# A change to a kernel

A Trainium2 kernel in raw Bass for eight cores. Each change is traced through the code before it is run; then its result is given, and at the end why.

## The inputs

From the reference program:

~~~python
D_MODEL = 1024
BATCH = 8
SEQ = 2048
DEPTH = 2
N_MIXERS = 4
GROUP_WIDTH = D_MODEL // N_MIXERS
D_MIX = N_MIXERS * GROUP_WIDTH
CONV_WIDTH = 31
POOL_WINDOWS = (2, 4, 8, 16)
POOL_GROUP = GROUP_WIDTH // len(POOL_WINDOWS)
SGU_HEADS = 4
SGU_HEAD_DIM = GROUP_WIDTH // SGU_HEADS
SGU_CHUNK = 128
ATT_HEADS = 4
HEAD_DIM = GROUP_WIDTH // ATT_HEADS
KV_DIM = HEAD_DIM
ROPE_DIM = HEAD_DIM // 4
ROPE_THETA = 500000.0
CMP_BLOCK = 32
CMP_STRIDE = 16
SLC_BLOCK = 64
N_SELECT = 8
N_LOCAL = 2
WINDOW = 512
Q_BLOCK = 128
N_BRANCH = 3
D_FF = 4 * D_MODEL
NORM_EPS = 1e-6
NEG_INF = -1e30
FORCE_SCORE = 1e9
IN_WIDTHS = (GROUP_WIDTH, GROUP_WIDTH, GROUP_WIDTH, GROUP_WIDTH, GROUP_WIDTH, ATT_HEADS * HEAD_DIM, KV_DIM, KV_DIM, KV_DIM, KV_DIM, KV_DIM, KV_DIM, ATT_HEADS * N_BRANCH)
D_IN = 5 * GROUP_WIDTH + ATT_HEADS * HEAD_DIM + 6 * KV_DIM + ATT_HEADS * N_BRANCH
def setup_inputs(seed: int = 0) -> dict:
    key = jax.random.key(seed)
    keys = iter(jax.random.split(key, 32))
    f32 = jnp.float32
    L = DEPTH
    def nrm(shape, scale):
        return jax.random.normal(next(keys), shape, f32) * scale
    def gain(shape):
        return 1.0 + nrm(shape, 0.05)
    x = jax.random.normal(next(keys), (BATCH, SEQ, D_MODEL), f32)
    positions = jnp.arange(SEQ, dtype=jnp.int32)[None, :] + jax.random.randint(next(keys), (BATCH, 1), 0, 4096, dtype=jnp.int32)
    return {
        'x': x,
        'positions': positions,
        'pre_mix_norm': gain((L, D_MODEL)),
        'post_mix_norm': gain((L, D_MODEL)),
        'pre_ffn_norm': gain((L, D_MODEL)),
        'post_ffn_norm': gain((L, D_MODEL)),
        'w_in': nrm((L, D_MODEL, D_IN), D_MODEL ** -0.5),
        'conv_w': nrm((L, CONV_WIDTH, GROUP_WIDTH), CONV_WIDTH ** -0.5),
        'conv_b': nrm((L, GROUP_WIDTH), 0.02),
        'conv_ln_g': gain((L, GROUP_WIDTH)),
        'conv_ln_b': nrm((L, GROUP_WIDTH), 0.02),
        'pool_w': nrm((L, len(POOL_WINDOWS), POOL_GROUP, POOL_GROUP), POOL_GROUP ** -0.5),
        'pool_scale': 1.0 + nrm((L, GROUP_WIDTH), 0.1),
        'sgu_ln_g': gain((L, GROUP_WIDTH)),
        'sgu_ln_b': nrm((L, GROUP_WIDTH), 0.02),
        'sgu_w': nrm((L, SGU_HEADS, SGU_CHUNK, SGU_CHUNK), SGU_CHUNK ** -0.5),
        'sgu_b': 1.0 + nrm((L, SGU_HEADS, SGU_CHUNK), 0.05),
        'cmp_k_pe': nrm((L, CMP_BLOCK, KV_DIM), 0.1),
        'cmp_k_w1': nrm((L, CMP_BLOCK * KV_DIM, KV_DIM), (CMP_BLOCK * KV_DIM) ** -0.5),
        'cmp_k_w2': nrm((L, KV_DIM, KV_DIM), KV_DIM ** -0.5),
        'cmp_v_pe': nrm((L, CMP_BLOCK, KV_DIM), 0.1),
        'cmp_v_w1': nrm((L, CMP_BLOCK * KV_DIM, KV_DIM), (CMP_BLOCK * KV_DIM) ** -0.5),
        'cmp_v_w2': nrm((L, KV_DIM, KV_DIM), KV_DIM ** -0.5),
        'w_out': nrm((L, D_MIX, D_MODEL), D_MIX ** -0.5),
        'ffn_w1': nrm((L, D_MODEL, D_FF), D_MODEL ** -0.5),
        'ffn_w2': nrm((L, D_FF, D_MODEL), D_FF ** -0.5),
    }
~~~

## The kernel

This version passes the check below. Parts that the changes do not touch are left out, as marked.

~~~python
import math
import numpy as np
from contextlib import ExitStack
import concourse.bass as bass
import concourse.mybir as mybir
from concourse.bass_utils import run_bass_kernel_spmd
F32 = mybir.dt.float32
BF16 = mybir.dt.bfloat16
I32 = mybir.dt.int32
AF = mybir.ActivationFunctionType
ALU = mybir.AluOpType
AX = mybir.AxisListType
S = 2048
D = 1024
NG = 4
DIN = 1932
DFF = 4096
L = 2
NU = L * NG
# ... lines 20 to 30 left out
    def inc(self, *event):
        self.count += self.by
        self.values[event] = self.count
        return self.sem, self.by
    def at(self, *event):
        return self.sem, self.values.get(event, self.by)
# ... lines 37 to 40 left out
        self.engine = engine
        self.seen = {}
    def wait_ge(self, sem, value):
        if self.seen.get(id(sem), 0) < value:
            self.seen[id(sem)] = value
            self.engine.wait_ge(sem, value)
# ... lines 47 to 54 left out
def host_consts():
# ... lines 56 to 70 left out
    sel = np.where(forced, 1e9, np.where(fut, -1e9, 0.0))
    c["c_sel"] = sel.reshape(16, 128, 32).transpose(1, 0, 2).reshape(128, 512).astype(np.float32)
# ... lines 73 to 93 left out
PIECES = [("A", 3), ("A", 3), ("B", 3), ("B", 3), ("feat", 1), ("feat", 3), ("feat", 5), ("feat", 7), ("feat", 8),
# ... lines 95 to 100 left out
N1_SQ = (2, 6, 11, 15)
N1_GUESS = 19
N1_SCALE = (24, 27, 29, 31)
CONV_AT = (20, 24, 27)
def steps_of(g):
    out = []
    i0 = 4 * g
    for br in (1, 0):
        for hp in range(2):
            for kt in range(0 if br == 0 else max(0, i0 - 4), i0 + 4):
                for h in (2 * hp, 2 * hp + 1):
                    out.append((br, hp, h, kt, max(kt, i0), i0 + 3 if br == 0 else min(kt + 4, i0 + 3)))
    return out
STEPS = [steps_of(g) for g in range(NG)]
FIRST = [sum(len(STEPS[v % NG]) for v in range(u)) for u in range(NU + 1)]
# ... lines 116 to 119 left out
class Plan:
    def __init__(self, rows):
        t = 0.0
        self.begin, self.end = {}, {}
        for name, cost in rows:
# ... lines 125 to 131 left out
def together(*threads):
    heads = [[next(t), t] for t in threads]
    while heads:
        head = min(heads, key=lambda h: h[0])
        yield head[0]
        try:
            head[0] = next(head[1])
        except StopIteration:
            heads.remove(head)
# ... lines 141 to 147 stand in the diff
    rows += first_middle() if u == 0 else middle()
# ... lines 149 to 169 stand in the diff
FFN = Plan([(None, 4.0)] + [(("w1", n), 1.73) for n in range(32)] + [(("w2", n), 0.865) for n in range(64)])
def joined(p):
    q = MIX[1].begin
    knots = [(0.0, mt(0, "s", 8)), (q["B", 0], mt(0, "s", 32)), (q["feat", 4], mt(0, "out", 2)), (q["feat", 5], mt(0, "out", 7, 2)),
# ... lines 174 to 177 left out
def mt(u, name, k, after=0):
    p = MIX[u].end[name, k] if after else MIX[u].begin[name, k]
    return (joined(p) if u == 1 else u - 0.12 + p) + 1e-4 * after
def nt(u, k, after=0):
    return mt(u - 1, "s", k, after)
def ft(v, name, k, after=0):
# ... lines 184 to 190 stand in the diff
    nc = bass.Bass("TRN2", target_bir_lowering=False, dynamic_dma_scratch_size=4096)
    def din(name, shape, dt=F32):
        return nc.dram_tensor(name, list(shape), dt, kind="ExternalInput").ap()
# ... lines 194 to 200 left out
    with ExitStack() as st:
# ... lines 202 to 205 left out
        def dma_signal(name):
            return signal(name, 16)
        ps = st.enter_context(nc.psum_tensor("ps", [128, 8, 512], F32))
# ... lines 209 to 211 left out
        hT = sb("hT", [128, 8, 512], BF16)
        hT2 = sb("hT2", [128, 8, 512], BF16)
# ... lines 214 to 220 left out
        RG = sb("RG", [128, 8 * 540], BF16)
        gT = sb("gT", [128, 2, 544], BF16)
# ... lines 223 to 235 left out
        tmpA = sb("tmpA", [128, 4, 528])
# ... lines 237 to 276 left out
        G = RG[:].rearrange("p (c t) -> p c t", c=8)
# ... lines 278 to 281 left out
        itmp = tmpA[:, 2, 0:512].rearrange("p (h t j) -> p h t j", h=4, t=4)
# ... lines 283 to 287 left out
        def conv_sums(u):
            return (PTflat[:, 0:2048] if u else fTflat[:, 24 * 512:28 * 512]).rearrange("p (n t) -> p n t", n=4)
        def ffn_in(u):
            return (hT[:].rearrange("p c t -> p (c t)") if u else fTflat[:, 24 * 512:32 * 512]).rearrange("p (i d) -> p i d", i=4)
# ... lines 292 to 313 left out
        xm_in = [dma_signal(f"xm_in{n}") for n in range(4)]
        xf_in = [dma_signal(f"xf_in{n}") for n in range(4)]
        x1_out = [dma_signal(f"x1_out{n}") for n in range(4)]
# ... lines 317 to 322 stand in the diff
        pe_qk = signal("pe_qk")
        pe_cmp = signal("pe_cmp")
        pe_cq = signal("pe_cq")
# ... lines 326 to 340 left out
        act_hT = signal("act_hT")
# ... lines 342 to 346 left out
        act_conv = signal("act_conv")
# ... lines 348 to 358 left out
        dve_hT = signal("dve_hT")
# ... lines 360 to 367 left out
        dve_conv = signal("dve_conv")
# ... lines 369 to 383 left out
        def second(v):
            if v < NU - 1:
                return [divmod(n, 4) for n in range(64)]
            return [divmod(n, 4) for n in range(36)] + [(j, ti) for ti in range(4) for j in range(9, 16)]
        T, A, V, G_ = nc.tensor, nc.scalar, nc.vector, nc.gpsimd
        def rows(u, i):
# ... lines 390 to 401 left out
        def user(u, k):
            if early(u, k):
                return (0, k - 6) if k >= 10 else None
            n = turn(u, k) - NWM
# ... lines 406 to 411 stand in the diff
                q.wait_ge(*pe_conv.at(u - 1, 1))
                q.wait_ge(*dve_conv.at(u - 1, "out"))
                q.wait_ge(*pe_ot.at(u - 1))
        def sync_program():
            q = Queue(nc.sync)
            dma = nc.sync.dma_start
            def load_x(u, i, what):
                if what == "n1":
# ... lines 420 to 424 left out
                elif u < NU - 1:
# ... lines 426 to 431 left out
                dma(out=xm[:, i, :], in_=src[rows(u, i), :]).then_inc(*xm_in[i].inc(what, u))
            def mixer():
                yield -1.0
                dma(out=posi[:], in_=pos_d).then_inc(*pos_in.inc())
                for i in range(4):
                    load_x(0, i, "n1")
                yield mt(0, "B", 0)
                for i in range(4):
                    load_x(1, i, "n1")
                for u in range(NU):
                    g = u % NG
                    for ch in range(2):
                        yield mt(u, "feat", 2 * ch + 1, 3)
                        wait_copy(q, u, ch)
                        for s in range(4):
                            for b in range(2):
                                dma(out=G[32 * s:32 * s + 32, 4 * ch + b, :], in_=gT[32 * b:32 * b + 32, ch, s:s + 540]).then_inc(*gcopy[ch].inc(u))
                    if u == 0:
                        dma(out=bc[:].rearrange("p a c -> p (a c)"), in_=P["sgu_ln"][0].partition_broadcast(128)).then_inc(*bc_in.inc(0))
                    if 0 < u < NU - 1:
                        yield mt(u, "cq", 0)
                        for i in range(4):
                            load_x(u + 1, i, "n1")
# ... lines 455 to 458 left out
                    if u == NG - 1:
                        yield mt(u, "sel", 0, 6)
# ... lines 461 to 465 left out
                    if u:
                        yield from tail(u)
                    if u == NG - 1:
                        dma(out=gpost[:, 0, :], in_=P["post"][1, 0].partition_broadcast(128)).then_inc(*post_in[0].inc(1))
            def tail(u):
                for i in range(4):
                    yield mt(u, "out", 2 * i + 1, 6)
                    q.wait_ge(*dve_x.at(u, i))
                    dma(out=x1_d[u // NG, rows(u, i), :], in_=xm[:, i, :]).then_inc(*x1_out[i].inc(u))
            def feed():
                for v in range(NU):
                    for i in range(4):
                        yield ft(v, "w2", 8 + 4 * i)
# ... lines 479 to 481 left out
                        dma(out=xf[:, i, :], in_=x1_d[v // NG, rows(v, i), :]).then_inc(*xf_in[i].inc(v))
            def finish():
                for v in range(NU):
                    for i in range(4):
# ... lines 486 to 488 left out
                        dma(out=dst[rows(v, i), :], in_=xf[:, i, :]).then_inc(*x2_out[i].inc(v))
                    if v == NG - 1:
                        dma(out=gpost[:, 1, :], in_=P["post"][1, 1].partition_broadcast(128)).then_inc(*post_in[1].inc(1))
            merged(mixer(), tail(0), feed(), finish())
# ... lines 493 to 495 left out
        def pool_program():
            q = Queue(nc.gpsimd)
            dma = nc.gpsimd.dma_start
            def load_wm(u, k):
                l = u // NG
                if user(u, k) is not None:
# ... lines 502 to 505 left out
                    elif name == "feat":
# ... lines 507 to 525 left out
            def wm_time(u, k):
# ... lines 527 to 530 left out
                if u == 1 and k < NWM:
                    return mt(0, "cp", 3, 3)
# ... lines 533 to 551 left out
                    G_.tensor_scalar(t, t, -0.5, 1.5, op0=ALU.mult, op1=ALU.add).then_inc(*pool_step.inc())
                    q.wait_ge(*pool_step.last())
                    G_.tensor_tensor(y, y, t, op=ALU.mult).then_inc(*(pool_step.inc() if k < 2 else pool_ln.inc(*name)))
# ... lines 555 to 561 stand in the diff
                    load_wm(0, k)
                q.wait_ge(*dve_const.at("zeros"))
                dma(out=kslc[64:96, :], in_=C["c_ebig"]).then_inc(*mask_in.inc())
# ... lines 565 to 569 left out
                layer(0)
                yield from together(*[work(u) for u in range(NU)])
            def work(u):
# ... lines 573 to 579 stand in the diff
                    todo.append(("n1", 0, nt(u + 1, N1_GUESS, 2) if u else mt(0, "cp", 3, 2)))
                if g == 0:
                    todo.append(("sguw", u // NG, mt(u, "conv", 0, 1)))
                if u == NG:
                    todo.append(("wpk", 0, mt(u - 1, "sgu", 1, 1)))
                for what, k, t in sorted(todo, key=lambda e: e[2]):
# ... lines 586 to 588 left out
                    elif what == "copy":
                        wait_copy(q, u, k)
                        for s in range(4):
                            for b in range(2, 4):
                                dma(out=G[32 * s:32 * s + 32, 4 * k + b, :], in_=gT[32 * b:32 * b + 32, k, s:s + 540]).then_inc(*gcopy_p[k].inc(u))
# ... lines 594 to 602 left out
                    elif what == "conv":
                        q.wait_ge(*dve_conv.at(u, "seed"))
                        newton(tmpA[:, 3, 0:512], nconv[:, 0], nconv[:, 1], (u, "conv"), (k,))
                    elif what == "n1":
                        q.wait_ge(*dve_bn.at(u + 1, "n1"))
                        newton(ssm[:, 0, :], nx[:, 0], nx[:, 1], (u + 1, "n1"))
# ... lines 609 to 613 left out
            def feed():
                for v in range(NU):
                    for k in range(32):
# ... lines 617 to 619 left out
                        else:
                            vv, kk = divmod(n - NWS, 32)
                            if kk < 16:
                                yield ft(vv, "w1", 2 * kk + 1, 1)
                                q.wait_ge(*pe_w1.at(vv, 2 * kk + 1))
                            else:
                                yield ft(vv, "w2", 4 * (kk - 16) + 3, 1)
# ... lines 627 to 629 left out
            def finish():
                for v in range(NU - 1):
                    yield ft(v, "w2", 63, 6)
# ... lines 633 to 635 left out
        def pe_program():
# ... lines 637 to 639 left out
            def head(u):
# ... lines 641 to 643 left out
                for i in range(4):
                    yield mt(u, "hT", i)
# ... lines 646 to 658 left out
                for n, (name, wid) in enumerate((("A", 384), ("B", 396))):
                    for i in range(4):
# ... lines 661 to 666 left out
                        for c in range(8):
# ... lines 668 to 670 left out
                            t = T.matmul(ps[:, b0 + i, 0:wid], lhsT=hT[:, c, i * 128:(i + 1) * 128], rhs=w, start=(c == 0), stop=(c == 7))
                        t.then_inc(*pe_tok.inc(u, name, i))
                def feature(n):
# ... lines 674 to 686 left out
                    for c in range(8):
                        w = piece(u, 4 + n // 2)[:, (n % 2) * 1024 + c * 128:(n % 2) * 1024 + (c + 1) * 128]
                        t = T.matmul(ps[:, b0 + n % 4, :], lhsT=w, rhs=hT[:, c, :], start=(c == 0), stop=(c == 7))
                    t.then_inc(*pe_feat.inc(u, n))
                for n in range(5):
                    yield mt(u, "feat", n)
# ... lines 693 to 704 left out
                for n in range(5, 9):
                    yield mt(u, "feat", n)
                    feature(n)
            def compress(u):
# ... lines 709 to 739 left out
                t.then_inc(*pe_cmp.inc(u, "w2"))
# ... lines 741 to 745 left out
                for h in range(4):
                    yield mt(u, "cq", h)
# ... lines 748 to 753 left out
                for h in range(4):
                    yield mt(u, "cp", h)
# ... lines 756 to 759 left out
            def convolve(u):
                l, g = divmod(u, NG)
                b0 = conv_bank(u)
                chb = conv_sums(u)
                for ch in range(2):
# ... lines 765 to 772 stand in the diff
                            t = T.matmul(ps[32 * b:32 * b + 32, b0 + ch, :], lhsT=wpk[:, 4 * ch + b, a, :], rhs=G[:, 4 * ch + b, 4 * a:4 * a + 512], start=(a == 0), stop=(a == 7))
                    t.then_inc(*pe_conv.inc(u, ch))
                if g:
                    yield mt(u, "sel", 0)
# ... lines 777 to 782 left out
                for k in range(2):
                    yield mt(u, "stat", k)
                    if k and u:
                        q.wait_ge(*dve_sel.at(u))
                    q.wait_ge(*(dve_conv.at(u, "bf") if k == 0 else act_conv.at(u, "sq")))
# ... lines 788 to 790 left out
                for ch in range(2):
                    yield mt(u, "pool", ch)
                    q.wait_ge(*act_conv.at(u, "hf", ch))
# ... lines 794 to 797 left out
                for pr in range(2):
                    yield mt(u, "sgu", pr)
                    q.wait_ge(*dve_vtok.at(u, 3))
                    q.wait_ge(*(act_conv.at(u, "mean") if pr == 0 else dve_conv.at(u, "var")))
# ... lines 802 to 810 left out
            def attend(u):
# ... lines 812 to 856 left out
            def tail(u):
                l, g = divmod(u, NG)
                yield mt(u, "ot", 0)
                q.wait_ge(*act_nsab.at(u))
                for ti in range(4):
                    for c in range(2):
                        t = T.transpose(psb[:, 0, c * 512 + ti * 128:c * 512 + (ti + 1) * 128], nsab[:, ti, c * 128:(c + 1) * 128], identb[:])
                t.then_inc(*pe_ot.inc(u))
                mix = [(convoT, 0), (convoT, 1), (mixedT, 0), (mixedT, 1), (uT, 0), (uT, 1), (nsaT, 0), (nsaT, 1)]
                q.wait_ge(*act_pool.at(u, 1))
                for n in range(8):
                    yield mt(u, "out", n)
                    i, dh = divmod(n, 2)
                    bank = 2 * (i % 2) + dh
                    q.wait_ge(*dve_nT.at(u))
                    q.wait_ge(*dve_conv.at(u, "out"))
                    if i >= 2:
                        q.wait_ge(*dve_x.at(u, i - 2))
                    wait_wm(u, 10 + 2 * dh)
                    wait_wm(u, 11 + 2 * dh)
                    for c in range(8):
                        src, cc = mix[c]
                        w = piece(u, 10 + 2 * dh + c // 4)[:, (c % 4) * 512:(c % 4 + 1) * 512]
                        t = T.matmul(ps[:, bank, :], lhsT=src[:, cc, i * 128:(i + 1) * 128], rhs=w, start=(c == 0), stop=(c == 7))
                    t.then_inc(*pe_out.inc(u, n))
                for i in range(4):
                    yield mt(u, "hT2", i)
                    q.wait_ge(*dve_x.at(u, 3))
                    q.wait_ge(*dve_hn.at(u, "ffn", i))
                    for c in range(8):
                        t = T.transpose(psb[:, c // 2, (c % 2) * 512 + i * 128:(c % 2) * 512 + (i + 1) * 128],
                                        ffn_in(u)[:, i, c * 128:(c + 1) * 128], identb[:])
                    t.then_inc(*pe_hn.inc(u, "ffn", i))
            def mixer():
                for u in range(NU):
                    if u != 1:
                        yield from head(u)
# ... lines 894 to 904 stand in the diff
                        yield ft(v, "w1", n)
                        q.wait_ge(*dve_hT.at(v, "ffn"))
                        q.wait_ge(*act_hT.at(v, "ffn"))
# ... lines 908 to 915 left out
                        for c in range(8):
# ... lines 917 to 919 left out
                            t = T.matmul(ps[:, 4 + n % 4, :], lhsT=w, rhs=hT2[:, c, :], start=(c == 0), stop=(c == 7))
                        t.then_inc(*pe_w1.inc(v, n))
                    for place, (j, ti) in enumerate(second(v)):
                        yield ft(v, "w2", place)
# ... lines 924 to 933 left out
                        for c in range(4):
                            if c == 2:
                                yield fp(v, "w2", place, 0.5)
# ... lines 937 to 939 left out
            merged(mixer(), tail(0), head(1), feed())
        def act_program():
# ... lines 942 to 946 left out
            def squares(u, i):
                if u > 1:
                    q.wait_ge(*pe_hn.at(u - 1, "mix", i))
                    q.wait_ge(*dve_vtok.at(u - 1, 3))
                    q.wait_ge(*pool_ln.at(u - 1, "n1"))
# ... lines 952 to 955 left out
                q.wait_ge(*xm_in[i].at("n1", u))
                waste = ffn_in(0)[:, 2 + i % 2, :] if u == 1 else hn[:, i, :]
                A.activation(out=waste, in_=xm[:, i, :], func=AF.Square, scale=1.0 / 32, accum_out=ssm[:, 0, i:i + 1]).then_inc(*act_ss.inc(u, "mix", i))
            def head(u):
                l, g = divmod(u, NG)
                b0 = head_bank(u)
                yield mt(u, "hT", 3, 1)
                q.wait_ge(*const_in.at("all"))
                if u > 1:
                    q.wait_ge(*pe_hn.at(u - 1, "ffn", 3))
# ... lines 966 to 972 stand in the diff
                    yield mt(u, "B", i, 1)
                    q.wait_ge(*pe_tok.at(u, "B", i))
                    if u:
# ... lines 976 to 981 left out
                    A.copy(vaug[:, 4 * g + i, :, 0:64], ps[:, b0 + i, 256:384].rearrange("p (b d) -> p b d", b=2))
                    A.activation(out=gth[:, i, :], in_=ps[:, b0 + i, 384:396], func=AF.Tanh, scale=0.5).then_inc(*act_tok.inc(u, i))
                def feature(n):
# ... lines 985 to 987 left out
                    if what == "gate":
                        if u:
                            q.wait_ge(*dve_conv.at(u - 1, "out"))
                        else:
                            q.wait_ge(*act_sin.at())
                        t = A.activation(out=tmpA[:, ch, 0:512], in_=src, func=AF.Tanh, scale=0.5)
                    elif what == "kvc":
                        q.wait_ge(*dve_cmp.at(u, "hist"))
                        t = A.copy(kvcT[:, 16:528], src)
                    elif what == "pool":
                        t = A.copy(tmpA[:, 2 + ch, 16:528], src)
                    else:
                        if u:
# ... lines 1001 to 1012 stand in the diff
            def compress(u):
                l, g = divmod(u, NG)
                if g == 0:
                    yield mt(u, "hid", 0) - 1e-5
                    q.wait_ge(*pe_cmp.at(u, "bias"))
                    if u:
                        q.wait_ge(*act_hid.at(u - 1))
                    for a in range(2):
                        half = slice(64 * a, 64 * a + 64)
                        t = A.copy(cbias[half, :], ps[half, 1 + a, 64:65])
                    t.then_inc(*act_hid.inc(u, "bias"))
                yield mt(u, "hid", 0, 2)
                q.wait_ge(*pe_cmp.at(u, "hid"))
                if g == 0:
                    q.wait_ge(*act_hid.at(u, "bias"))
                for a in range(2):
                    half = slice(64 * a, 64 * a + 64)
                    t = A.activation(out=hid[half, :], in_=ps[half, 1 + a, 0:32], func=AF.Gelu_apprx_tanh, bias=cbias[half, :])
                t.then_inc(*act_hid.inc(u))
                if u == 0:
                    for i in range(4):
                        yield mt(0, "hid", 0, 4) if i < 2 else mt(0, "conv", 0, 4)
                        squares(1, i)
                nk = 32 * g + 32
                for h in range(4):
                    yield mt(u, "cq", h, 1)
                    q.wait_ge(*pe_cq.at(u, h))
                    q.wait_ge(*dve_rope.at(u, 3))
                    A.activation(out=PT[0:nk, h, :], in_=ps[0:nk, h, :], func=AF.Exp, scale=SCALE).then_inc(*act_pc.inc(u, h))
            def convolve(u):
                l, g = divmod(u, NG)
                b0 = conv_bank(u)
                for ch in range(2):
                    yield mt(u, "conv", ch, 1)
                    q.wait_ge(*pe_conv.at(u, ch))
                    q.wait_ge(*dve_mixed.at(u, 1))
                    A.activation(out=tmpA[:, ch, 0:512], in_=ps[:, b0 + ch, :], func=AF.Identity, scale=0.5, bias=cols[:, l, 16 + ch:17 + ch]).then_inc(*act_conv.inc(u, "hf", ch))
                yield mt(u, "conv", 1, 2)
                q.wait_ge(*act_conv.at(u, "hf", 1))
                A.activation(out=conv_sums(u)[:, 2:4, :], in_=tmpA[:, 0:2, 0:512], func=AF.Square).then_inc(*act_conv.inc(u, "sq"))
                yield mt(u, "stat", 0, 1)
                q.wait_ge(*pe_stat.at(u, 0))
                A.activation(out=tmpA[:, 2, 0:512], in_=ps[:, b0 + 2, :], func=AF.Identity, scale=1.0 / 256).then_inc(*act_conv.inc(u, "mean"))
                for ch in range(2):
                    yield mt(u, "pool", ch, 1)
                    q.wait_ge(*pe_pool.at(u, ch))
                    A.activation(out=mixedT[:, ch, :], in_=ps[:, b0 + ch, :], func=AF.Identity, scale=cols[:, l, 22 + ch:23 + ch]).then_inc(*act_pool.inc(u, ch))
            def attend(u):
                l, g = divmod(u, NG)
                for n, (br, hp, h, kt, qlo, qhi) in enumerate(STEPS[g]):
                    N = FIRST[u] + n
                    ncol = (qhi - qlo + 1) * 128
                    if 0 < u < NU - 1 and n in N1_SQ:
                        yield nt(u + 1, n, 1)
                        squares(u + 1, N1_SQ.index(n))
                    if n == CONV_AT[1]:
                        yield mt(u, "s", n - 1, 2)
                        q.wait_ge(*dve_conv.at(u, "z"))
                        A.activation(out=tmpA[:, 2:4, 0:512], in_=tmpA[:, 0:2, 0:512], func=AF.Tanh).then_inc(*act_conv.inc(u, "t"))
                    yield mt(u, "s", n, 1)
                    q.wait_ge(*pe_s.at(N))
                    if n < NPT:
                        q.wait_ge(*(pe_stat.at(u, 1) if u else pe_cp.at(0, 3)))
                    if N >= NPT:
                        q.wait_ge(*pe_pv.at(N - NPT))
                    A.activation(out=PT[:, N % NPT, 0:ncol], in_=ps[:, n % 2, 0:ncol], func=AF.Exp, scale=SCALE).then_inc(*act_p.inc(N))
            def tail(u):
                l, g = divmod(u, NG)
                yield mt(u, "s", len(STEPS[g]) + LAG - 1, 6)
                q.wait_ge(*dve_oacc.at(u, 0, 1))
                A.copy(nsab[:], oacc[:]).then_inc(*act_nsab.inc(u))
                for i in range(4):
                    yield mt(u, "out", 2 * i + 1, 1)
                    q.wait_ge(*(pe_feat.at(u, 8) if u else pe_stat.at(0, 1)))
                    q.wait_ge(*pe_out.at(u, 2 * i + 1))
                    b0 = 2 * (i % 2)
                    A.activation(out=ffn_in(u)[:, i, :].rearrange("p (a d) -> p a d", a=2), in_=ps[:, b0:b0 + 2, :], func=AF.Square, scale=1.0 / 32,
                                 accum_out=ssm[:, 1, i:i + 1]).then_inc(*act_ss.inc(u, "y", i))
                    std(u, "y", i)
                    if i:
                        yield mt(u, "out", 2 * i + 1, 2)
                        ffn_squares(u, i - 1)
                yield mt(u, "out", 7, 5)
                ffn_squares(u, 3)
                yield mt(u, "hT2", 3, 1)
# ... lines 1098 to 1104 stand in the diff
                yield -0.9
                A.dma_start(out=cols[:].rearrange("p l c -> p (l c)"), in_=P["p_cols"]).then_inc(*const_in.inc())
                A.dma_start(out=invp[:], in_=C["c_invpool"]).then_inc(*const_in.inc("all"))
# ... lines 1108 to 1113 left out
                A.activation(out=trig[:, 0:2].rearrange("p a i j -> p (a i j)"), in_=tmpA[:, 0, 0:272], func=AF.Sin).then_inc(*act_sin.inc())
                for u in range(NU):
                    if u != 1:
                        yield from head(u)
# ... lines 1118 to 1128 stand in the diff
                A.activation(out=ffn_in(u)[:, i, :], in_=xm[:, i, :], func=AF.Square, scale=1.0 / 32, accum_out=ssm[:, 2, i:i + 1]).then_inc(*act_ss.inc(u, "ffn", i))
                std(u, "ffn", i)
            def feed():
                for v in range(NU):
                    for n in range(32):
                        yield ft(v, "w1", n, 1)
# ... lines 1135 to 1142 left out
                    for dh in range(2):
                        for ti in range(4):
                            n = 32 * dh + 28 + ti
                            yield ft(v, "w2", n, 1)
                            q.wait_ge(*pe_w2.at(v, n))
                            if dh == 0:
                                q.wait_ge(*dve_f.at(v, 28 + ti))
                                A.copy(yb[:, ti, :], ps[:, 4 + ti, :])
                            elif v < NU - 1:
                                A.copy(y2[:, ti, :], ps[:, 4 + ti, :])
# ... lines 1153 to 1156 left out
                            if dh and v == NU - 1:
# ... lines 1158 to 1161 left out
            merged(mixer(), tail(0), head(1), feed())
        def dve_program():
# ... lines 1164 to 1168 left out
            def start():
# ... lines 1170 to 1174 left out
                V.memset(gT[:, :, 542:544], 0.0)
# ... lines 1176 to 1179 left out
                posf = tmpA[:, 1, 400:417]
                ang = tmpA[:, 3, 0:136]
                a2 = tmpA[:, 0, 0:272].rearrange("p (w n) -> p w n", w=2)
                k2 = tmpA[:, 1, 0:272].rearrange("p (w n) -> p w n", w=2)
                ki = tmpA[:, 2, 0:272].bitcast(I32).rearrange("p (w n) -> p w n", w=2)
# ... lines 1185 to 1223 left out
            def n1_guess(u):
# ... lines 1225 to 1230 left out
                guess(ssm[:, 0, :], nx[:, 0]).then_inc(*dve_bn.inc(u, "n1"))
            def n1_scale(u, i):
                q.wait_ge(*pool_ln.at(u, "n1"))
# ... lines 1234 to 1236 left out
            def norm_ahead(u, n):
                scale = N1_SCALE if u else (3, 4, 5, 6)
                if u < NU - 1:
# ... lines 1240 to 1258 left out
            def pooling(u, ch):
                l, g = divmod(u, NG)
                Pn = tmpA[:, 2 + ch, :]
                T1, T2 = tmpA[:, 0, :], tmpA[:, 1, :]
# ... lines 1263 to 1295 left out
            def head(u):
                l, g = divmod(u, NG)
                b0 = head_bank(u)
                rtmp, qr = rotated(u)
# ... lines 1300 to 1307 stand in the diff
                    V.tensor_copy(gT[:, :, 0:30], gT[:, :, 512:542])
                    V.tensor_copy(kvcT[:, 0:16], kvcT[:, 512:528]).then_inc(*dve_cmp.inc(u, "hist"))
                else:
                    after()
                    V.memset(poolh[:], 0.0)
                    V.memset(gT[:, :, 0:30], 0.0)
# ... lines 1314 to 1317 left out
                yield mt(u, "hT", 3, 1)
                if u > 1:
                    q.wait_ge(*pe_hn.at(u - 1, "ffn", 3))
# ... lines 1321 to 1327 stand in the diff
                    V.memset(kwin[64:96, :], 0.0)
                    V.memset(qx[64:96, :, :], 0.0)
                for i in range(4):
# ... lines 1331 to 1368 left out
                for ch in range(2):
                    n = 2 * ch + 1
                    yield mt(u, "feat", n, 2)
# ... lines 1372 to 1374 left out
                    V.scalar_tensor_tensor(gT[:, ch, 30:542], tmpA[:, ch, 0:512], 1.0, ps[:, b0 + n, :], op0=ALU.add, op1=ALU.mult).then_inc(*dve_feat.inc(u, n))
# ... lines 1376 to 1383 left out
                yield mt(u, "feat", 5, 2)
                pooling(u, 0)
                if u == 0:
                    yield mt(u, "feat", 7, 2)
                    pooling(u, 1)
            def compress(u):
# ... lines 1390 to 1392 left out
                q.wait_ge(*pe_cmp.at(u, "w2"))
# ... lines 1394 to 1412 left out
                else:
                    yield mt(0, "cq", 3, 4)
                    n1_guess(1)
                yield mt(u, "cp", 3, 1)
# ... lines 1417 to 1451 left out
            def convolve(u):
                l, g = divmod(u, NG)
                b0 = conv_bank(u)
# ... lines 1455 to 1460 stand in the diff
                    V.tensor_copy(qx[64:96, :, :], psb[64:96, 3, 0:512].unsqueeze(1).to_broadcast([32, 4, 512])).then_inc(*dve_sel.inc(u))
                elif u:
# ... lines 1463 to 1475 stand in the diff
                q.wait_ge(*pe_stat.at(u, 1))
                q.wait_ge(*dve_conv.at(u, "bf"))
                after()
                V.scalar_tensor_tensor(var, ps[:, b0 + 3, :], 1.0 / 256, var, op0=ALU.mult, op1=ALU.subtract).then_inc(*dve_conv.inc(u, "var"))
                q.wait_ge(*act_conv.at(u, "sq"))
                step(V.tensor_tensor(hf, hf, mean.unsqueeze(1).to_broadcast([128, 2, 512]), op=ALU.subtract))
                q.wait_ge(*dve_conv.at(u, "var"))
                step(V.tensor_scalar(var, var, EPS, None, op0=ALU.add))
                after()
                guess(var, nconv[:, 0]).then_inc(*dve_conv.inc(u, "seed"))
                for pr in range(2):
                    yield mt(u, "sgu", pr, 1)
# ... lines 1488 to 1490 left out
            def attend(u):
                l, g = divmod(u, NG)
                gs = gsig[:].rearrange("p t (h b) -> p h t b", h=4)
                hf = tmpA[:, 0:2, 0:512]
                def conv_scale():
                    q.wait_ge(*pool_ln.at(u, "conv"))
                    q.wait_ge(*dve_conv.at(u, "seed"))
                    step(V.tensor_tensor(hf, hf, nconv[:, 0].unsqueeze(1).to_broadcast([128, 2, 512]), op=ALU.mult))
                    after()
                    for ch in range(2):
                        t = V.tensor_scalar(tmpA[:, ch, 0:512], tmpA[:, ch, 0:512], lnh[:, l, ch:ch + 1], lnh[:, l, 2 + ch:3 + ch], op0=ALU.mult, op1=ALU.add)
                    t.then_inc(*dve_conv.inc(u, "z"))
                def conv_silu():
                    q.wait_ge(*act_conv.at(u, "t"))
                    q.wait_ge(*dve_conv.at(u, "z"))
                    if u:
                        q.wait_ge(*pe_out.at(u - 1, 7))
                    V.scalar_tensor_tensor(convoT[:], tmpA[:, 2:4, 0:512], 1.0, tmpA[:, 0:2, 0:512], op0=ALU.add, op1=ALU.mult).then_inc(*dve_conv.inc(u, "out"))
# ... lines 1509 to 1523 left out
                for n in range(len(STEPS[g]) + LAG):
                    yield from norm_ahead(u, n)
                    if n == CONV_AT[0]:
                        yield mt(u, "s", n, 1)
                        conv_scale()
                    if n == CONV_AT[2]:
# ... lines 1530 to 1534 left out
            def tail(u):
                l, g = divmod(u, NG)
                yield mt(u, "ot", 0, 1)
                q.wait_ge(*pe_ot.at(u))
                V.tensor_copy(nsaT[:], psb[:, 0, :].rearrange("p (c t) -> p c t", c=2)).then_inc(*dve_nT.inc(u))
                def residual(i):
                    norm(u, "y", i)
                    q.wait_ge(*post_in[0].at(l))
                    q.wait_ge(*xm_in[i].at("res", u))
                    y = ps[:, 2 * (i % 2):2 * (i % 2) + 2, :]
                    step(V.scalar_tensor_tensor(y, y, rsm[:, 1, i:i + 1], gpost[:, 0, :].rearrange("p (a d) -> p a d", a=2), op0=ALU.mult, op1=ALU.mult))
                    after()
                    x = xm[:, i, :].rearrange("p (a d) -> p a d", a=2)
                    V.tensor_tensor(x, y, x, op=ALU.add).then_inc(*dve_x.inc(u, i))
                def ffn_norm(i):
                    norm(u, "ffn", i)
                    V.tensor_scalar(ffn_in(u)[:, i, :], xm[:, i, :], rsm[:, 2, i:i + 1], None, op0=ALU.mult).then_inc(*dve_hn.inc(u, "ffn", i))
                for i in range(4):
                    yield mt(u, "out", 2 * i + 1, 3)
                    residual(i)
                    if i:
                        yield mt(u, "out", 2 * i + 1, 4)
                        ffn_norm(i - 1)
                yield mt(u, "out", 7, 7)
                ffn_norm(3)
                yield mt(u, "hT2", 3, 1)
# ... lines 1561 to 1567 stand in the diff
                yield -1.0
                start()
                for i in range(4):
# ... lines 1571 to 1574 left out
                for u in range(NU):
                    if u != 1:
                        yield from head(u)
# ... lines 1578 to 1588 stand in the diff
                        yield ft(v, "w1", n, 2)
                        q.wait_ge(*act_relu.at(v, n))
                        if v:
# ... lines 1592 to 1599 left out
            def finish():
# ... lines 1601 to 1604 left out
                for v in range(NU):
                    last = v == NU - 1
                    if not last:
                        yield ft(v, "w2", 63, 5)
# ... lines 1609 to 1631 left out
            merged(mixer(), tail(0), head(1), feed(), finish())
# ... lines 1633 to 1638 left out
def laid_out(inputs):
# ... lines 1640 to 1652 left out
    feat = np.zeros((L, 10, 128, 1024), np.float32)
    for n, c in enumerate(FEAT_COLS):
        feat[:, n] = f[..., c:c + 128].reshape(L, 128, 1024)
    o["w_feat"] = feat.reshape(L, 5, 2, 128, 1024).transpose(0, 1, 3, 2, 4).reshape(L, 5, 128, 2048)
# ... lines 1657 to 1675 left out
def make_in_maps(inputs, consts):
    maps = []
    shared = laid_out(inputs)
    for b in range(8):
# ... lines 1680 to 1684 left out
        maps.append(m)
# ... lines 1686 to 1697 left out
~~~

## The check

Each version is built for the chip and then run in the instruction-level simulator with its race detector on. The run must end, and the outputs must be finite and agree with the reference within bounds. A version can fail by a data race, a semaphore race, a deadlock, NaN or inf, wrong values, a read of memory that it has not written, or a refusal by the build. The simulator fills memory that was never written with NaN and refuses most reads of bytes that still belong to an earlier tile.

## Change 1, to the kernel above

~~~diff
--- before.py
+++ after.py
@@ -141,7 +141,7 @@
 def mixer_plan(u):
     g = u % NG
     ns = len(STEPS[g])
-    rows = [(("hT", i), 0.6) for i in range(4)] + [(None, 2.5)]
+    rows = [(("hT", i), 0.6) for i in range(4)] + [(None, 3.5)]
     rows += [(("A", i), 1.3) for i in range(4)] + [(("B", i), 1.35) for i in range(4)]
     rows += [(("feat", n), 1.75) for n in range(5)] + [(("qk", k), 0.6) for k in range(3)]
     rows += [(("feat", n), 1.75) for n in range(5, 9)]
@@ -149,21 +149,25 @@
     turns = {LAST[g][b] + LAG for b in LAST[g] if b != (0, 1)}
     for n in range(ns + LAG):
         rows.append((("s", n), 0.6))
+        if u == 0 and n == 3:
+            rows += [(("sgu", 0), 0.9), (("sgu", 1), 0.9)]
         if n in turns:
-            rows.append((None, 1.5))
-    rows += [(None, 4.0), (("ot", 0), 0.6), (None, 1.0)]
-    rows += [(("out", n), 1.75) for n in range(8)]
-    rows += [(None, 5.0)] + [(("hT2", i), 0.6) for i in range(4)] + [(None, 2.0)]
+            rows.append((None, 2.2))
+        if 0 < u < NU - 1 and n - 1 in N1_SQ or u and n == CONV_AT[1]:
+            rows.append((None, 1.0))
+    rows += [(None, 4.6), (("ot", 0), 0.6), (None, 1.0)]
+    for n in range(8):
+        rows += [(("out", n), 1.75), (None, 0.9 if n in (3, 5) else 0.0)]
+    rows += [(None, 5.0)] + [(("hT2", i), 0.6) for i in range(4)] + [(None, 2.8)]
     return Plan(rows)
 def first_middle():
     rows = [(None, 0.5), (("hid", 0), 4.0), (("conv", 0), 3.5), (("cw2", 0), 0.3), (("conv", 1), 3.5), (("sel", 0), 0.1), (("ckT", 0), 0.1), (None, 0.5)]
-    rows += [(("cq", h), 0.3) for h in range(4)] + [(("stat", 0), 0.5), (("stat", 1), 0.5)]
-    rows += [(("pool", 0), 0.3), (("pool", 1), 0.3), (("sgu", 0), 0.9), (("sgu", 1), 0.9)]
-    return rows + [(("cp", h), 0.4) for h in range(4)] + [(None, 2.5)]
+    rows += [(("cq", h), 0.3) for h in range(4)] + [(("stat", 0), 0.5), (("stat", 1), 0.5), (("pool", 0), 0.3), (("pool", 1), 0.3)]
+    return rows + [(None, 1.0)] + [(("cp", h), 0.4) for h in range(4)] + [(None, 2.5)]
 def middle():
     rows = [(None, 1.0), (("hid", 0), 4.0), (None, 1.5), (("cw2", 0), 0.3), (None, 3.0), (("ckT", 0), 0.1), (None, 1.5)]
-    rows += [(("cq", h), 0.3) for h in range(4)] + [(None, 2.0)] + [(("cp", h), 0.4) for h in range(4)] + [(None, 3.0)]
-    rows += [(("conv", 0), 7.0), (("conv", 1), 7.0), (("sel", 0), 0.4), (None, 1.5), (("stat", 0), 0.5), (("stat", 1), 0.5)]
+    rows += [(("cq", h), 0.3) for h in range(4)] + [(None, 2.8)] + [(("cp", h), 0.4) for h in range(4)] + [(None, 3.8)]
+    rows += [(("conv", 0), 7.0), (("conv", 1), 7.0), (("sel", 0), 0.4), (None, 2.2), (("stat", 0), 0.5), (("stat", 1), 0.5)]
     rows += [(("pool", 0), 0.3), (("pool", 1), 0.3), (None, 1.5), (("sgu", 0), 1.7), (("sgu", 1), 1.7)]
     return rows
 MIX = [mixer_plan(u) for u in range(NU)]
@@ -184,7 +188,7 @@
     b, e = (v + 1 if v else 0.88), v + 2
     return b + (e - b) * FFN.end[name, k] + 1e-4 * after if after else b + (e - b) * FFN.begin[name, k]
 def xt(v, k):
-    return v + 2.03 + 0.02 * k if v < NU - 1 else ft(v, "w2", 60 + k, 3)
+    return v + 2.055 + 0.02 * k if v < NU - 1 else ft(v, "w2", 60 + k, 3)
 def fp(v, name, k, share):
     return ft(v, name, k) + share * (ft(v, name, k, 1) - ft(v, name, k))
 def build_program(tables):
@@ -317,6 +321,7 @@
         x2_out = [dma_signal(f"x2_out{n}") for n in range(4)]
         gcopy = [dma_signal(f"gcopy{ch}") for ch in range(2)]
         gcopy_p = [dma_signal(f"gcopy_p{ch}") for ch in range(2)]
+        gcopy_a = [dma_signal(f"gcopy_a{ch}") for ch in range(2)]
         pe_hn = signal("pe_hn")
         pe_tok = signal("pe_tok")
         pe_feat = signal("pe_feat")
@@ -406,6 +411,9 @@
             if n < 0:
                 return None
             return (0, n) if n < NWM else divmod(n + 10, NPIECE)
+        def wait_shifted(q, u, ch):
+            q.wait_ge(*gcopy[ch].at(u))
+            q.wait_ge(*(gcopy_p if u else gcopy_a)[ch].at(u))
         def wait_copy(q, u, ch):
             q.wait_ge(*dve_feat.at(u, 2 * ch + 1))
             if u:
@@ -555,7 +563,7 @@
             def mixer():
                 yield -1.0
                 dma(out=identb[:], in_=C["c_ident"]).then_inc(*ident_in.inc())
-                q.wait_ge(*xm_in[1].at("n1", 0))
+                q.wait_ge(*xm_in[0].at("n1", 0))
                 for k in range(NWM):
                     load_wm(0, k)
                 for k in range(4, 10):
@@ -573,7 +581,7 @@
                 g = u % NG
                 pieces = list(range(10 if u == 0 else 0, NPIECE))
                 todo = [("load", k, wm_time(u, k)) for k in pieces]
-                todo += [("copy", ch, mt(u, "feat", 2 * ch + 1, 3)) for ch in range(2)]
+                todo += [("copy", ch, mt(u, "feat", 2 * ch + 1, 3)) for ch in range(2) if u]
                 todo += [("pc", h, mt(u, "cq", h, 3)) for h in range(4)]
                 todo += [("v", 0, mt(u, "B", 3, 4))] + [("conv", k, mt(u, "s", 1 + k, 4)) for k in range(3)]
                 if u < NU - 1:
@@ -765,8 +773,7 @@
                     yield mt(u, "conv", ch)
                     if u:
                         q.wait_ge(*dve_imp.at(u, "out", 0))
-                    q.wait_ge(*gcopy[ch].at(u))
-                    q.wait_ge(*gcopy_p[ch].at(u))
+                    wait_shifted(q, u, ch)
                     q.wait_ge(*wpk_in.at(l))
                     for a in range(8):
                         for b in range(4):
@@ -894,11 +901,10 @@
                     if u:
                         yield from compress(u)
                         yield from convolve(u)
+                        yield from attend(u)
+                        yield from tail(u)
                     else:
-                        yield from together(compress(u), convolve(u))
-                    yield from attend(u)
-                    if u:
-                        yield from tail(u)
+                        yield from together(compress(u), convolve(u), attend(u))
             def feed():
                 for v in range(NU):
                     for n in range(32):
@@ -966,7 +972,7 @@
                 elif u:
                     q.wait_ge(*pe_feat.at(0, 8))
                 q.wait_ge(*pe_hn.at(u, "mix", 3))
-                for c in (2, 3, 6, 7):
+                for c in (2, 3, 6):
                     t = A.activation(out=hT[:, c, :], in_=psb[:, b0 + c // 2, (c % 2) * 512:(c % 2 + 1) * 512], func=AF.Identity, scale=cols[:, l, c:c + 1])
                 t.then_inc(*act_hT.inc(u, "mix"))
                 for i in range(4):
@@ -1001,12 +1007,21 @@
                             q.wait_ge(*pe_out.at(u - 1, 7))
                         t = A.activation(out=uT[:, ch, :], in_=src, func=AF.Gelu_apprx_tanh)
                     t.then_inc(*act_feat.inc(u, n))
+                def first_copies(ch):
+                    wait_copy(q, 0, ch)
+                    for s in range(4):
+                        for b in range(2, 4):
+                            A.dma_start(out=G[32 * s:32 * s + 32, 4 * ch + b, :], in_=gT[32 * b:32 * b + 32, ch, s:s + 540]).then_inc(*gcopy_a[ch].inc(0))
                 for n in (0, 2, 4):
                     yield mt(u, "feat", n, 1)
                     feature(n)
+                    if u == 0 and n == 2:
+                        first_copies(0)
                 yield mt(u, "qk", 1, 1)
                 q.wait_ge(*pe_qk.at(u, 1))
                 A.copy(qx[0:64, 2:4, :], psb[0:64, b0 + 2, :].rearrange("p (h t) -> p h t", h=2)).then_inc(*act_q.inc(u))
+                if u == 0:
+                    first_copies(1)
                 for n in (5, 6, 7, 8):
                     yield mt(u, "feat", n, 1)
                     feature(n)
@@ -1098,7 +1113,7 @@
                 q.wait_ge(*pe_hn.at(u, "ffn", 3))
                 if u:
                     q.wait_ge(*pe_w1.at(u - 1, 31))
-                for c in (2, 3, 6, 7):
+                for c in (2, 3, 6):
                     t = A.activation(out=hT2[:, c, :], in_=psb[:, c // 2, (c % 2) * 512:(c % 2 + 1) * 512], func=AF.Identity, scale=cols[:, l, 8 + c:9 + c])
                 t.then_inc(*act_hT.inc(u, "ffn"))
             def mixer():
@@ -1118,11 +1133,10 @@
                     if u:
                         yield from compress(u)
                         yield from convolve(u)
+                        yield from attend(u)
+                        yield from tail(u)
                     else:
-                        yield from together(compress(u), convolve(u))
-                    yield from attend(u)
-                    if u:
-                        yield from tail(u)
+                        yield from together(compress(u), convolve(u), attend(u))
             def ffn_squares(u, i):
                 q.wait_ge(*dve_x.at(u, i))
                 q.wait_ge(*act_ss.at(u, "y", i))
@@ -1300,8 +1314,7 @@
                 yield mt(u, "hT", 0)
                 if u:
                     for ch in range(2):
-                        q.wait_ge(*gcopy[ch].at(u - 1))
-                        q.wait_ge(*gcopy_p[ch].at(u - 1))
+                        wait_shifted(q, u - 1, ch)
                     q.wait_ge(*pe_cmp.at(u - 1, "hid"))
                     q.wait_ge(*dve_mixed.at(u - 1, 1))
                 if g:
@@ -1321,7 +1334,7 @@
                 elif u:
                     q.wait_ge(*pe_feat.at(0, 8))
                 q.wait_ge(*pe_hn.at(u, "mix", 3))
-                for c in (0, 1, 4, 5):
+                for c in (0, 1, 4, 5, 7):
                     t = V.tensor_scalar(hT[:, c, :], psb[:, b0 + c // 2, (c % 2) * 512:(c % 2 + 1) * 512], cols[:, l, c:c + 1], None, op0=ALU.mult)
                 t.then_inc(*dve_hT.inc(u, "mix"))
                 if u == 0:
@@ -1455,6 +1468,9 @@
                 if u:
                     yield mt(u, "conv", 0, 1)
                     values_norm(u)
+                yield mt(u, "conv", 1, 3)
+                q.wait_ge(*act_conv.at(u, "hf", 1))
+                V.tensor_copy(conv_sums(u)[:, 0:2, :], tmpA[:, 0:2, 0:512]).then_inc(*dve_conv.inc(u, "bf"))
                 if g:
                     yield mt(u, "sel", 0, 1)
                     q.wait_ge(*pe_sel.at(u))
@@ -1463,13 +1479,10 @@
                     yield mt(u, "sel", 0, 1)
                     q.wait_ge(*pe_pv.at(FIRST[u] - 1))
                     V.memset(qx[64:96, :, :], 0.0).then_inc(*dve_sel.inc(u))
-                yield mt(u, "sel", 0, 3)
-                q.wait_ge(*act_conv.at(u, "hf", 1))
-                V.tensor_copy(conv_sums(u)[:, 0:2, :], tmpA[:, 0:2, 0:512]).then_inc(*dve_conv.inc(u, "bf"))
                 if u == 0:
                     yield mt(u, "ckT", 0, 3)
                     values_norm(u)
-                yield mt(u, "stat", 1, 2)
+                yield mt(u, "stat", 1, 2) if u else mt(0, "cp", 3, 2)
                 mean, var, hf = tmpA[:, 2, 0:512], tmpA[:, 3, 0:512], tmpA[:, 0:2, 0:512]
                 q.wait_ge(*act_conv.at(u, "mean"))
                 step(V.tensor_tensor(var, mean, mean, op=ALU.mult))
@@ -1561,7 +1574,7 @@
                 q.wait_ge(*pe_hn.at(u, "ffn", 3))
                 if u:
                     q.wait_ge(*pe_w1.at(u - 1, 31))
-                for c in (0, 1, 4, 5):
+                for c in (0, 1, 4, 5, 7):
                     t = V.tensor_scalar(hT2[:, c, :], psb[:, c // 2, (c % 2) * 512:(c % 2 + 1) * 512], cols[:, l, 8 + c:9 + c], None, op0=ALU.mult)
                 t.then_inc(*dve_hT.inc(u, "ffn"))
             def mixer():
@@ -1578,11 +1591,10 @@
                     if u:
                         yield from compress(u)
                         yield from convolve(u)
+                        yield from attend(u)
+                        yield from tail(u)
                     else:
-                        yield from together(compress(u), convolve(u))
-                    yield from attend(u)
-                    if u:
-                        yield from tail(u)
+                        yield from together(compress(u), convolve(u), attend(u))
             def feed():
                 for v in range(NU):
                     for n in range(32):
~~~

### Trace

1. The hunks in order.
 - Plan rows: idle gaps grow. For u == 0, `("sgu", 0)` and `("sgu", 1)` move from `first_middle` to just after row `("s", 3)`.
 - `xt`: 2.03 becomes 2.055.
 - `gcopy_a`: two new DMA semaphores.
 - `wait_shifted`: `gcopy` plus `gcopy_p` (u > 0) or `gcopy_a` (u == 0).
 - Pool: waits `xm_in[0]` instead of `xm_in[1]`, and its `copy` entries are limited to u > 0.
 - PE `convolve` and DVE `head` use `wait_shifted`.
 - The three mixers run `together(compress, convolve, attend)` at u == 0.
 - ACT `hT` and `hT2`: c = 7 leaves (2, 3, 6, 7).
 - ACT `first_copies` issues eight DMAs per ch.
 - DVE `hT` and `hT2`: c = 7 joins (0, 1, 4, 5).
 - DVE `convolve`: the `bf` copy moves ahead of the selection block, and the variance at u = 0 moves to `mt(0, "cp", 3, 2)`.

2. Plan rows. Is any key lost? At u = 0, `first_middle` no longer gives `sgu`, but the loop adds both at n == 3, and n reaches 3 since `STEPS[0]` is long. For u > 0 `middle()` keeps them. Each key appears once. In the tail, every `("out", n)` for n = 0..7 is still added. Closed.

3. Semaphore of the shifted copies at u = 0. Sync writes b = 0, 1 with `gcopy[ch]`: 4 × 2 × 16 = 128. ACT writes b = 2, 3 with `gcopy_a[ch]`: 128. The destinations `G[32s:32s+32, 4ch+b]` are disjoint from Sync's. PE waits for both full counts through `wait_shifted`, so no partial value is relied on. At u = 1, Pool's first `gcopy_p` event reaches 128 and u = 2 reaches 256; `values` is keyed by event, so dropping u = 0 shifts the counts consistently. Closed by the per-event table.

4. Who writes `gT` before the ACT DMAs read it? `wait_copy(q, 0, ch)` waits `dve_feat.at(0, 2 * ch + 1)`, incremented by the write of `gT[:, ch, 30:542]`. The pads 0:30 and 542:544 are memset earlier on the DVE; the lines deciding their completion lie partly in omitted text, but the wait is the one Pool used. Overwrite at u = 1: DVE `head(1)` calls `wait_shifted(q, 0, ch)`, covering `gcopy_a`. Rewrites of `G` at u = 1 wait `pe_conv.at(0, 1)`, and that matmul waited on `gcopy_a`. Closed.

5. Can ACT deadlock at `first_copies`? For ch = 0 it sits after `feature(2)` and needs `dve_feat(0, 1)`, which needs ACT's gate from `feature(0)` and PE's feature 1. ch = 1 comes after `qk` and needs `dve_feat(0, 3)`, whose gate is ACT's feature 2. All producers stand earlier. No cycle.

6. Moved `bf` copy, u > 0. It writes `PTflat` 0:1024, i.e. PT slots 0 and 1, which held the compressed exponentials. Is it still ordered after their readers without the `pe_sel` wait? It waits `act_conv(u, "hf", 1)`, which waits `pe_conv(u, 1)`; PE issued that after the `cp` matmuls and after `dve_imp.at(u, "out", 0)`. Matmuls complete in program order by the Trainium skill's TensorE page. ACT's `sq` writes slots 2:4 behind the same chain. Closed as far as printed.

7. The u = 0 merge. PE conv 0, conv 1, stat and pool come before `cp`; `sgu` comes after score 3. PE `sgu` 1 waits `dve_conv(0, "var")`, and the DVE computes it at `cp, 3, 2`, before the score rows. `var` needs `act_conv "mean"` and `pe_stat(0, 1)`, both earlier. Scores 2 and 3 reuse banks 0 and 1 after exponentials on ACT, which wait `pe_cp(0, 3)`. No cycle shows. `conv_scale` at n = 20 needs Pool's Newton results at scores 1 to 3, after `seed`. The banks of `sgu` against the attention accumulators depend on omitted lines of `conv_bank` and `attend`. Unresolved there, with no visible fault.

8. Pool's start. Waiting `xm_in[0]` only throttles loads into fresh tiles; the event `("n1", 0)` exists for i = 0. Closed.

9. `hT` split. The source is `psb[:, b0 + c // 2, (c % 2) * 512:(c % 2 + 1) * 512]`; psb is a bf16 view with 1024 columns in each 2 KiB bank. Before:
 - ACT c = 2, 3 in bank b0+1 and c = 6, 7 in bank b0+3.
 - DVE c = 0, 1 in bank b0 and c = 4, 5 in bank b0+2.
 No bank was shared. After:
 - ACT c = 6 reads bytes 0:1024 of bank b0+3.
 - DVE c = 7 reads bytes 1024:2048 of bank b0+3, all 128 partitions.
 Does something order the two? Both engines wait `pe_hn.at(u, "mix", 3)`. For u > 1 both add `pe_hn.at(u - 1, "ffn", 3)`; for u = 1, `pe_feat.at(0, 8)`. ACT's increment `act_hT` comes after c = 6, but DVE's c = 7 waits for no `act_hT`; `dve_hT` is likewise not waited on by ACT before c = 6. So nothing orders them.

10. Does that count although both are reads on disjoint columns? The Trainium skill's PSUM page says two different engines on one bank × quadrant collide, ScalarE-read with VectorE-read included, whatever the columns, and that a semaphore must guard by bank. In time ACT's c = 6 is its third operation and DVE's c = 7 its fifth, so they may well miss each other: 512 elements cost ACT about 0.6 µs and the DVE about 0.66 µs, giving roughly 1.2–1.8 µs against 2.6–3.3 µs. Only timing separates them, and queue backlog on ACT can shift it.

11. `hT2` has the same shape. ACT c = 6 and DVE c = 7 share bank 3, both after `pe_hn.at(u, "ffn", 3)` and `pe_w1.at(u - 1, 31)`, with no cross wait. ACT may be delayed there by merged work. The pair repeats in every unit, the first being `hT` at u = 0. The SBUF destinations `hT2[:, 6]` and `hT2[:, 7]` are disjoint, and consumers printed in the feed wait for both `dve_hT` and `act_hT`, so values are intact if no collision occurs.

12. Weighing. The copies, the moved `bf` and the queue orders close. The one fault the printed lines show is the unordered ACT and DVE access to one PSUM bank, at u = 0 in `hT` and again in `hT2`. It is forecast to be reported as a bank conflict by the race detector; the doubt is whether a read against a read that does not overlap in simulated time is reported. If it is not, a pass is the likely outcome, with the `sgu` bank placement at u = 0 as the remaining risk.

Verdict before the run: it fails with a data race (chance of passing: 36 in 100).

### Result

The version failed with a data race.

~~~text
PsumBankConflict: PSUM bank conflict (core 0): DVE READ(ps) and the earlier Activation READ(ps) both use PSUM bank 3, partitions 0-31, and nothing orders them: the earlier instruction is Activation instruction #15 and engine DVE is only synchronized with Activation instructions through #12.
Prior Instruction I-14615 : ACT Activation out=[dt.bfloat16@hT_set+3072:[[4096, 128], [1, 512]]] in=[dt.bfloat16@ps_set+3072:[[8192, 128], [1, 512]], 0, dt.float32@cols_set+6:[[48, 128], [1, 1]], 0] func=ActivationFunctionType.Identity  update:S[act_hT]++1
Current Instruction I-18282 : DVE TensorScalarPtr out=[dt.bfloat16@hT_set+3584:[[4096, 128], [1, 512]]] in=[dt.bfloat16@ps_set+3584:[[8192, 128], [1, 512]], dt.float32@cols_set+7:[[48, 128], [1, 1]]] op0=AluOpType.mult reverse0=False op1=AluOpType.bypass reverse1=False apply_transpose=False is_tensor_scalar_addr=False is_scalar_tensor_tensor=False is_tensor_tensor_scan=False negate_second_output=False  update:S[dve_hT]++1
~~~

## Trying a fix

Step 9 found this fault and step 11 its twin. The message's ACT read `ps_set+3072` is c = 6 and the DVE read `ps_set+3584` is c = 7, both in bank 3, with nothing ordering DVE past Activation #12. A three-to-five split must share a bank, so DVE needs `act_hT` before c = 7, in both loops.

~~~diff
--- before.py
+++ after.py
@@ -1336,4 +1336,6 @@
                 q.wait_ge(*pe_hn.at(u, "mix", 3))
                 for c in (0, 1, 4, 5, 7):
+                    if c == 7:
+                        q.wait_ge(*act_hT.at(u, "mix"))
                     t = V.tensor_scalar(hT[:, c, :], psb[:, b0 + c // 2, (c % 2) * 512:(c % 2 + 1) * 512], cols[:, l, c:c + 1], None, op0=ALU.mult)
                 t.then_inc(*dve_hT.inc(u, "mix"))
@@ -1576,4 +1578,6 @@
                     q.wait_ge(*pe_w1.at(u - 1, 31))
                 for c in (0, 1, 4, 5, 7):
+                    if c == 7:
+                        q.wait_ge(*act_hT.at(u, "ffn"))
                     t = V.tensor_scalar(hT2[:, c, :], psb[:, c // 2, (c % 2) * 512:(c % 2 + 1) * 512], cols[:, l, 8 + c:9 + c], None, op0=ALU.mult)
                 t.then_inc(*dve_hT.inc(u, "ffn"))
~~~

`act_hT` is incremented by ACT's c = 6, its last read of the shared bank, so DVE's c = 7 then follows it in both loops. Both engines reach these loops at the same planned point behind the same PE waits, so a wait cycle is unlikely. The remaining risk is a fault hidden by the first, chiefly the banks of `sgu` and the later variance read at u = 0, which rest on left-out lines. Chance of passing: 72 in 100.

The patched version passed the check.

The patched version passed, so the waits before c = 7 close the reported pair, and no further fault showed; it was not run on a chip. The patch cures the fault and keeps the three-to-five split. It gives up the freedom of the DVE's c = 7 to run before or beside ACT's c = 6. The `hT2` wait rests on the same code shape: no run tested that hunk alone.

## Why change 1 failed

The deciding rule is on the Trainium skill's PSUM page: two different engines must not be in one bank × quadrant at the same time, read against read included, whatever the columns, so a semaphore has to guard by bank × quadrant, or more simply by bank. Both reads here cover all 128 partitions, so they share every quadrant of bank 3. In the kernel before the change each engine had whole banks in these loops. On a chip an overlap raises `PSUM_COLLISION`, and colliding reads mostly return wrong data. The message does not say whether the two reads overlap in time.

The trace in hindsight. The forecast was right. Steps 9 and 10 decided it: the bank split by hand, then the read-read rule. The message answers step 12's doubt, that such a pair might not be reported when it does not overlap: the ground it gives is missing order, and it names no overlap. Step 11's `hT2` pair has the same shape and is not named in the message; the patched version orders it too.

Step 10's time estimate is doubtful: 0.66 µs is the DVE's 1× rate, but a bf16 PSUM source with unit step can run at 2×, about 0.4 µs per operation by the Trainium skill's VectorE page. The fifth DVE operation would then start near 1.6 µs, inside ACT's estimated 1.2–1.8 µs, so "they may well miss each other" is not supported. Step 11 is too broad in one point: the wait for `pe_w1.at(u - 1, 31)` stands under `if u:` and is absent at u = 0. Neither slip changes the verdict, since the missing order stands. Step 7 left the `sgu` banks at u = 0 open on left-out lines; the patched version keeps that move and passed, which settles it for the simulator. Steps 4 and 6 also leaned partly on unprinted lines.

To carry over. When a share of PSUM reads moves between ACT and the DVE, list the 2 KiB banks each engine touches afterwards; where both engines touch the same 32-partition quadrant of a bank, semaphore waits must order the two accesses, even two reads of disjoint columns.
